# A change to a kernel

A Trainium2 kernel in raw Bass. Each change is traced through the code before it is run; then its result is given, and at the end why.

## The inputs

From the reference program:

~~~python
D_MODEL = 1024
BATCH = 1
SEQ = 512
DEPTH = 2
MEM_LEN = 256
D_FF = 2816
CONV_CH = 256
CONV_W = 31
SC_CH = 256
SC_W = 3
N_HEADS = 8
HEAD_DIM = 64
ATT_W = N_HEADS * HEAD_DIM
IDX_HEADS = 4
IDX_DIM = 64
TOPK_MAX = 256
Q_BLOCK = 128
ROPE_THETA = 10000.0
XA_HEADS = 4
XA_DIM = D_MODEL // XA_HEADS
MIX_W = CONV_CH + SC_CH + ATT_W
SPLIT_SIZES = (CONV_CH, CONV_CH,
               SC_CH, SC_CH, SC_CH,
               ATT_W, ATT_W, ATT_W,
               IDX_HEADS * IDX_DIM, IDX_DIM, IDX_HEADS)
N_IN = sum(SPLIT_SIZES)
SPLIT_POINTS = tuple(int(v) for v in np.cumsum(SPLIT_SIZES)[:-1])
IDX_SCALE = (IDX_HEADS ** -0.5) * (IDX_DIM ** -0.5)
RET_HEADS = 4
RET_QK_DIM = 64
RET_V_DIM = 128
RET_CHUNK = 128
DIFF_HEADS = 4
DIFF_HEAD_DIM = 64
DIFF_V_DIM = 2 * DIFF_HEAD_DIM
FFN_HIDDEN = ((int(math.ceil(8 * D_MODEL / 3)) + 255) // 256) * 256
NORM_EPS = 1e-6
RET_Q_W = RET_HEADS * RET_QK_DIM
RET_V_W = RET_HEADS * RET_V_DIM
DIFF_V_W = DIFF_HEADS * DIFF_V_DIM
def setup_inputs(seed=0):
    out = dict(first_inputs(seed))
    for name, value in second_inputs(seed + 1).items():
        if name != "x":
            out[name + "_2"] = value
    return out
def setup_inputs(seed=0):
    import zlib
    import numpy as np
    out = dict(_drawn_inputs(seed))
    spreads = {}
    factors = {'ffn1_norm': 3.291,
     'conf_ln_g': 4.903,
     'conf_ln_b': 4.841,
     'xa_norm': 8.0,
     'mem_norm': 8.0,
     'ffn2_norm': 5.337,
     'final_norm': 3.314,
     'ret_norm_2': 17.005,
     'diff_norm_2': 12.894,
     'ffn_norm_2': 2.979,
     'final_norm_2': 8.119}
    for name, (base, spread) in spreads.items():
        noise = np.random.default_rng([zlib.crc32(name.encode()), seed]).standard_normal(out[name].shape)
        drawn = base * np.exp(spread * noise) if base else spread * noise
        out[name] = __import__('jax').numpy.asarray(drawn.astype(out[name].dtype))
    for name, factor in factors.items():
        out[name] = (out[name] * factor).astype(out[name].dtype)
    return out
~~~

## The kernel

This version passes the check below. Parts that the changes do not touch are left out, as marked.

~~~python
import math
from contextlib import ExitStack, contextmanager
import numpy as np
import concourse.bass as bass
from concourse import mybir
F32 = mybir.dt.float32
F32R = mybir.dt.float32r
I32 = mybir.dt.int32
ACT = mybir.ActivationFunctionType
ALU = mybir.AluOpType
AX_X = mybir.AxisListType.X
P = 128
S = 512
D = 1024
F = 2816
KT = D // P
NQ = S // P
MEM = 256
RING = 4
CH = KT * P
BIG = 1e30
TAKEN = -3e38
EPS = 1e-6
LN_EPS = 1e-5
TAPS, SC_TAPS = 31, 3
TOPK = 128
ROUNDS = TOPK // 8
PAD, SC_PAD = TAPS - 1, SC_TAPS - 1
MADE, ADDED = 2 * TAPS, 2 * TAPS - 2
LOG_GAMMA = [math.log(1.0 - 2.0 ** (-5 - h)) for h in range(4)]
SLOPE = [2.0 ** (-8.0 * (h + 1) / 4) for h in range(4)]
LAM_INIT = [0.8 - 0.6 * math.exp(-0.3 * m) for m in range(2)]
TWO_PI = (6.28125, 0.0019350051879882812, 2 * math.pi - 6.28125 - 0.0019350051879882812)
ROUND = 1.5 * 2 ** 23
C_ID, C_ONE, C_ROT, C_DIST, C_NEG, C_DEC, C_BIG, C_INV = 0, 128, 256, 384, 896, 1408, 1920, 2048
C_N = C_INV + 1
G_FFN1, G_FINAL, G_MIX, G_XA, G_MEM, G_FFN2, G_ATTN2, G_FINAL2, G_FFNN2 = 0, 16, 24, 40, 56, 72, 88, 104, 112
G_DW, G_DWB = 128, 252
G_JOINT = 280
G_LNG, G_LNB, G_SC, G_RET, G_DIF = 256, 260, 264, 276, 278
G_N = 3 * P
# ... lines 42 to 45 left out
C_AV, C_AG, C_BG, C_CG, C_BH, C_Q, C_K, C_V = 3, 5, 7, 9, 11, 13, 17, 21
C_V2 = C_V + 2
IN2 = [12, 16, 20, 21, 13, 17, 22, 23, 14, 18, 0, 2, 15, 19, 4, 5, 1, 3, 6, 7, 8, 9, 10, 11]
D_Q, D_K, D_V = [0, 4, 8, 12], [1, 5, 9, 13], [2, 6]
R_Q, R_K, R_V, R_G = [10, 16], [11, 17], [14, 18], 20
VALUES2 = [c + e for c in D_V + R_V for e in range(2)]
ITEM0 = 4
R_SLOTS = [12, 13, 14, 15, 18, 19, 20, 21]
R_HEADS = {16: (0, 1), 22: (2, 3)}
R_BACK = {20: (0, 1)}
F_GROUPS = [(0, 8), (8, 8), (16, 6)]
F_TILES = F // P
N_FFN = 2 * F_TILES + KT * len(F_GROUPS)
O_MIX = N_FFN
O_OUT = O_MIX + len(IN1)
O_WQ = O_OUT + 8
O_KV = O_WQ + 8
O_WO = O_KV + 16
# ... lines 64 to 69 left out
FREE = -1
L2_AT = [2 * N_L1, 2 * N_L1 + N_L2]
assert all((n + c) % RING < 3 for n in L2_AT for c in D_V + R_V)
LAG = 3
ROPES, SCORES1, TRANS1, PV1, PVMM1 = 3, 32, 48, 12, 8
EARLY = 4
TAP_STEPS = range(7, 24)
def taps_at(c):
    n = len(TAP_STEPS)
    return range((c - TAP_STEPS[0]) * MADE // n, (c - TAP_STEPS[0] + 1) * MADE // n) if c in TAP_STEPS else range(0)
ROUNDS_AT = [0] * 3 + [2, 2, 1, 3, 3, 4, 3, 3, 3] + [2] * 4 + [1, 1, 1, 2, 5, 0]
LATE_ROUNDS = [0, 2, 4]
LATE_BLOCKS = {0: (0,), 1: (1,), 2: (2, 3)}
LATE_PARTS = (8, 9, 12, 14)
assert sum(ROUNDS_AT) + sum(LATE_ROUNDS) == 3 * ROUNDS
def rounds_before(p):
    return sum(ROUNDS_AT[:p])
WTILES = [0, 128, 384, 768]
# ... lines 88 to 104 left out
    def __init__(self, base, i=0):
        self.base, self.i = base, i
        self.slot, self.no, self.turn = base % RING, base + 4 * i, base // RING + i
    def plus(self, c):
        return At(self.base + c, self.i)
def swapped(n, c):
    return c if (n - c % 2) % RING < 3 else c ^ 1
class Chain:
    def __init__(self, sem):
        self.sem, self.base, self.k = sem, 0, 0
    def done(self, eng, ins):
        ins.then_inc(self.sem, 1)
        self.k += 1
        eng.wait_ge(self.sem, self.base + self.k)
    @contextmanager
    def loop(self, eng, start, end, per):
        base, k = self.base, self.k
        with eng.Fori(start, end) as i:
            self.base = base + (i - start) * per
            yield i
            assert self.k == k + per, f"per should be {self.k - k}"
        self.base, self.k = base, k + per * (end - start)
def two_blocks(nc, A, out):
    ctx = ExitStack()
    with ctx:
        def sb(name, shape, dt=F32):
            return ctx.enter_context(nc.sbuf_tensor(name, shape, dt))
        def sem(name):
            return ctx.enter_context(nc.semaphore(name))
        x = sb("x", [P, KT * S])
        raw = sb("raw", [P, RING, CH])
        w_hi, w_lo = sb("w_hi", [P, RING, CH], F32R), sb("w_lo", [P, RING, CH], F32R)
        const = sb("const", [P, C_N])
        par = sb("par", [P, G_N])
        cos_t, sin_t = sb("cos_t", [P, S]), sb("sin_t", [P, S])
# ... lines 140 to 142 left out
        with ExitStack() as operands:
            u_hi, u_lo, h_hi, h_lo = (
                operands.enter_context(nc.sbuf_tensor(n, [P, KT * S], F32R)) for n in ("u_hi", "u_lo", "h_hi", "h_lo"))
        spare = sb("spare", [P, 4 * KT * S])
        U_HI, U_LO, H_HI = 0, KT, 2 * KT
        bank = [ctx.enter_context(nc.psum_tensor(f"bank{i}", [P, S], F32)) for i in range(8)]
        def from_slot(n):
            return [bank[(n + i) % RING] for i in range(RING)] + bank[RING:]
        def two_slots(w, p, k):
            slots = slice(p.slot, p.slot + 2) if p.slot < 3 else slice(0, RING, 3)
            return w[:, slots, k * P:(k + 1) * P]
        def block_at(p, t, banks=None):
            o = banks[t // 2] if banks else bank[(p.slot + t // 2) % RING]
            return o[:, t % 2 * 2 * P:t % 2 * 2 * P + 2 * P]
        def view(at, n):
            return mem[:, at:at + n]
        def tile(t, k, n=1):
            if isinstance(k, int):
                return t[:, k * S:(k + n) * S]
            return t[:, bass.ds(k * S, n * S)]
        def col(k):
            return par[:, k:k + 1] if isinstance(k, int) else par[:, bass.ds(k, 1)]
        def f32(ap):
            return ap.bitcast(F32)
        ident, rot = const[:, C_ID:C_ID + P], const[:, C_ROT:C_ROT + P]
        ones = const[:, C_ONE:C_ONE + P]
        one = const[:, C_ONE:C_ONE + 1]
        y_buf = [view(13572, S), view(14084, S)]
        square, diag = y_buf
# ... lines 172 to 178 left out
        def pair_of(i):
            return early_s[i] if i < 3 else pair_s[i % 4]
# ... lines 181 to 220 left out
        neg_max = [small[:, i:i + 1] for i in range(8)]
        row_sum = [small[:, 8 + i:9 + i] for i in range(8)]
        row_inv = [small[:, 16 + i:17 + i] for i in range(8)]
        var, inv = small[:, 24:28], small[:, 28:32]
        ln_var, ln_inv = small[:, 32:36], small[:, 36:40]
        w_idx = small[:, 40:56]
        max8 = small[:, 56:64]
        d_var, r_var = small[:, 64:80], small[:, 80:96]
        minus_half = small[:, 96:112]
        neg_lam = small[:, 112:114]
        lam_s = small[:, 114:118]
        half_pi = small[:, 118:119]
        mem_var, mem_inv = small[:, 120:122], small[:, 122:124]
        j_var, j_inv = ln_var, ln_inv
        D_BANK = ((4, 5), (0, 1))
        V_BANK = (7, 4)
        R_BANK = (6, 5)
        I_BANK = (4, 5, 6, 7)
        S_BANK, T_BANK = (4, 5, 3), (6, 7)
        raw_in = [sem(f"raw_in{i}") for i in range(RING)]
        setup_in, x_landed, mem_landed, stored = sem("setup_in"), [sem(f"x_landed{t}") for t in range(NQ)], sem("mem_landed"), sem("stored")
        j_squared, j_diag_set, j_bc, j_set, z_rounded = (sem(n) for n in ("j_squared", "j_diag_set", "j_bc", "j_set", "z_rounded"))
        y_scaled = [sem(f"y_scaled{t}") for t in range(NQ)]
        first_in, par_in_set, x_squared = sem("first_in"), sem("par_in_set"), sem("x_squared")
        rounded = sem("rounded")
        split = sem("split")
        tiles = sem("tiles")
        taken = sem("taken")
        u_rounded, u_ready = sem("u_rounded"), sem("u_ready")
        sq_sum = sem("sq_sum")
        stat_mm, stat_var, stat_inv, stat_diag, stat_bc, rstd_set = (
            sem(n) for n in ("stat_mm", "stat_var", "stat_inv", "stat_diag", "stat_bc", "rstd_set"))
        x_set, x_tr = sem("x_set"), sem("x_tr")
        par_tr, par_set, tab_set, pool_set = sem("par_tr"), sem("par_set"), sem("tab_set"), sem("pool_set")
        tab_sin = sem("tab_sin")
        f_tanh, f_prod, f_rounded, f_ready = sem("f_tanh"), sem("f_prod"), sem("f_rounded"), sem("f_ready")
        rot_mm, roped, changed = sem("rot_mm"), sem("roped"), [sem(f"changed{i}") for i in range(2)]
        r_inv, p_early = sem("r_inv"), sem("p_early")
        k_low, sined, cosined = sem("k_low"), sem("sined"), sem("cosined")
        wi_tr, wi_set = sem("wi_tr"), sem("wi_set")
        idx_mm, idx_relu, idx_add = sem("idx_mm"), sem("idx_relu"), sem("idx_add")
        pads, a_tanh, a_glu = sem("pads"), sem("a_tanh"), sem("a_glu")
        tap_made, tap_added = sem("tap_made"), sem("tap_added")
        y_made, y_rounded, y_ready = sem("y_made"), sem("y_rounded"), sem("y_ready")
        v_mm, v_set = sem("v_mm"), sem("v_set")
        ln_mean, ln_cent, ln_sq, ln_mm, ln_v, ln_i, ln_d, ln_bc, ln_y, ln_z, ln_t = (
            sem(n) for n in ("ln_mean", "ln_cent", "ln_sq", "ln_mm", "ln_v", "ln_i", "ln_d", "ln_bc", "ln_y", "ln_z", "ln_t"))
        masked = sem("masked")
        s_mm, s_min, p_exp, p_norm, t_mm, t_set, pv_mm = (
            sem(n) for n in ("s_mm", "s_min", "p_exp", "p_norm", "t_mm", "t_set", "pv_mm"))
        o_rounded, o_ready = sem("o_rounded"), sem("o_ready")
        mem_sq, mem_v, mem_i, mem_n, mem_tr, gm_rounded, gm_ready = (
            sem(n) for n in ("mem_sq", "mem_v", "mem_i", "mem_n", "mem_tr", "gm_rounded", "gm_ready"))
        r_mm, r_dec, dec_set, rpv_mm, g_tanh, al_set = (
            sem(n) for n in ("r_mm", "r_dec", "dec_set", "rpv_mm", "g_tanh", "al_set"))
        d_squared, d_var_set, d_inv_set, d_scaled, d_tr = (
            sem(n) for n in ("d_squared", "d_var_set", "d_inv_set", "d_scaled", "d_tr"))
        r_squared, r_var_set, r_inv_set, r_scaled, r_tr, r_out, r_gated, r_rounded, r_ready = (
            sem(n) for n in ("r_squared", "r_var_set", "r_inv_set", "r_scaled", "r_tr", "r_out", "r_gated", "r_rounded", "r_ready"))
        chain_v, chain_a, chain_p = sem("chain_v"), sem("chain_a"), sem("chain_p")
        W = {n: A[n].rearrange("l (k p) n -> l p k n", p=P) for n in (
            "ffn1_w_gate", "ffn1_w_up", "ffn1_w_down", "w_in", "w_out", "xa_wq", "xa_wkv", "xa_wo",
            "ffn2_w_gate", "ffn2_w_up", "ffn2_w_down", "w_in_2", "w_out_2", "w_gate_2", "w_up_2", "w_down_2")}
        block = ctx.enter_context(nc.Block())
        @block.sync
        def _(sp_e):
            def load(p, w, l, k0, kn, c, width=P):
                sp_e.wait_ge(split, p.no + 1)
                dst = raw[:, p.slot, 0:kn * P].rearrange("p (k n) -> p k n", n=P)[:, :, 0:width]
                cols = slice(c, c + width) if isinstance(c, int) else bass.ds(c, width)
                sp_e.dma_start(dst, w[l, :, k0:k0 + kn, cols]).then_inc(raw_in[p.slot], 16)
            def load_ffn(n, l, gate, up, down, ahead=0):
                for f0, fn in F_GROUPS:
                    with sp_e.Fori(0 if f0 else ahead, fn // 2) as i:
                        for j in range(4):
                            load(At(n + j, i), W[up if j % 2 else gate], l, 0, KT, (i * 2 + (f0 + j // 2)) * P)
                    n = n + 2 * fn
                    with sp_e.Fori(0, 2) as i:
                        for j in range(4):
                            load(At(n + j, i), W[down], l, f0, fn, (i * 4 + j) * P)
                    n = n + 8
            def load_plain(n, l, name, chunks, first=0, values=False):
                with sp_e.Fori(0, chunks // 4) as i:
                    for j in range(4):
                        load(At(n + j, i), W[name], l, 0, KT, (i * 4 + (first + (swapped(n + j, j) if values else j))) * P)
            sp_e.dma_start(const[:, 0:2 * P], A["consts"][:, 0:2 * P]).then_inc(first_in, 16)
            sp_e.dma_start(par_in[0:2 * KT, 0:P], A["ffn1_norm"].rearrange("l (i c) -> (l i) c", c=P)).then_inc(first_in, 16)
            for t in range(NQ):
                sp_e.dma_start(x_in[:, t * D:(t + 1) * D], A["x"][0, t * P:(t + 1) * P, :]).then_inc(x_landed[t], 16)
# ... lines 310 to 326 left out
            for i, name in enumerate(("lambda_q1_2", "lambda_k1_2", "lambda_q2_2", "lambda_k2_2")):
                sp_e.dma_start(lam_in[:, i * P:(i + 1) * P],
                               A[name].rearrange("(o l) d -> o (l d)", o=1).to_broadcast([P, P])).then_inc(setup_in, 16)
            sp_e.dma_start(const[:, 2 * P:C_N], A["consts"][:, 2 * P:C_N]).then_inc(setup_in, 16)
            for l in range(2):
                n = L1_AT[l]
# ... lines 333 to 359 left out
        def _(pe):
            mm = nc.tensor.matmul
            def chunk(p, rhs_hi, rhs_lo, kn=KT, last=None, n=S, ks=None, order=None, to=None, after=None):
# ... lines 363 to 371 left out
                for k in ks:
# ... lines 373 to 378 left out
                    mm(o, w_hi[:, s, w], rhs_lo[:, r], start=False, stop=False)
                    ins = mm(o, w_lo[:, s, w], rhs_hi[:, r], start=False, stop=k == order[-1])
                if ks[-1] == order[-1]:
                    ins.then_inc(tiles, 1)
            def stat(q):
                pe.wait_ge(sq_sum, 8 * q)
                for t in range(NQ):
                    ins = mm(bank[7][:, t:t + 1], sumsq[:, t * P:(t + 1) * P], one, start=True, stop=True)
                if q == 8:
                    for t in range(NQ):
                        ins = mm(bank[7][:, NQ + t:NQ + t + 1], j_sum[:, t * P:(t + 1) * P], one, start=True, stop=True)
                ins.then_inc(stat_mm, 1)
            def spread(q):
                pe.wait_ge(stat_diag, q + 1)
                mm(bank[7][:, :], ones, diag, start=True, stop=True).then_inc(stat_bc, 1)
            def first_two(p, q, j, **kw):
                last = (u_ready, 8 * q + 8)
                if j == 0:
                    pe.wait_ge(u_ready, 8 * q + 6)
                chunk(p, u_hi, u_lo, last=last if j == 0 else None)
                if j == 0 and q and q != 8:
                    stat(q)
                if j == 1 and q and q != 8:
                    spread(q)
            def result_transpose(k):
                pe.wait_ge(z_rounded, k + 1)
                if k >= 2:
                    pe.wait_ge(x_set, 16 + k - 1)
                for t in range(NQ):
                    ins = nc.tensor.transpose(bank[4 + k % 2][:, t * P:(t + 1) * P], z_in[:, k * S + t * P:k * S + (t + 1) * P], ident)
                ins.then_inc(x_tr, 1)
# ... lines 410 to 443 left out
            def plain(at, chunks, hi, lo, n=S, last=None):
                if last is not None:
                    pe.wait_ge(last[0], last[1] - 2)
                    for j in range(4):
                        chunk(At(at + j), hi, lo, n=n, last=last if j == 0 else None)
                with pe.Fori(0 if last is None else 1, chunks // 4) as i:
                    for j in range(4):
                        chunk(At(at + j, i), hi, lo, n=n)
            def rotate(r0, r, n, src, rows=P):
                pe.wait_ge(taken, n + RING + 1)
                if r >= 2:
                    pe.wait_ge(roped, r0 + r - 1)
                mm(bank[R_BANK[r % 2]][0:rows, :], rot[0:rows, 0:rows], src[0:rows, :], start=True, stop=True).then_inc(rot_mm, 1)
            def transposes(e, src, blocks, to, width=P):
                for j in range(blocks):
                    ins = nc.tensor.transpose(bank[to][:, j * P:(j + 1) * P], src[:, j * P:(j + 1) * P], ident)
                ins.then_inc(e, 1)
            def values(p, hi, lo, blocks, outs, last, n=S, after=None):
# ... lines 462 to 467 left out
                for t, o in zip(blocks, outs):
                    for k in range(KT):
                        u = slice(k * n + t * P, k * n + (t + 1) * P)
                        mm(o, hi[:, u], two_slots(w_hi, p, k), start=k == 0, stop=False)
                        mm(o, hi[:, u], two_slots(w_lo, p, k), start=False, stop=False)
                        ins = mm(o, lo[:, u], two_slots(w_hi, p, k), start=False, stop=k == KT - 1)
                    if t == last:
# ... lines 475 to 477 left out
            def values_half(n, c, hi, lo, to=None, after=None):
                p, blocks = At(n - c % 2), (2, 3) if c % 2 else (0, 1)
                values(p, hi, lo, blocks, [block_at(p, t, to) for t in blocks], NQ - 1, after=after)
            pe.wait_ge(first_in, 32)
            nc.tensor.transpose(bank[3][:, 0:2 * KT], par_in[0:2 * KT, 0:P], const[0:2 * KT, C_ID:C_ID + 2 * KT]).then_inc(par_tr, 1)
            for t in range(NQ):
                pe.wait_ge(x_landed[t], 16)
# ... lines 485 to 491 left out
            for l in range(2):
                L = L1_AT[l]
# ... lines 494 to 496 left out
                for c in range(C_V2):
# ... lines 498 to 504 left out
                    if p == 1:
                        rotate(r0, 0, n0, y_buf[0], 64)
                        for t in range(NQ):
                            ins = nc.tensor.transpose(bank[7][:, 4 * t:4 * t + 4], y_buf[0][64:68, t * P:(t + 1) * P],
                                                      const[64:68, C_ID + 64:C_ID + 68])
                        ins.then_inc(wi_tr, 1)
                    if 1 <= p < 3:
# ... lines 512 to 524 left out
                def pv_pair(c):
                    pe.wait_ge(t_set, t0 + 8 * c + 8)
                    if c % 2 == 0:
                        pe.wait_ge(v_set, 10 * l + 3 + 3 * (c // 2))
                    if c:
                        pe.wait_ge(o_ready, PV1 * l + c)
                    for j in range(NQ):
                        for e in range(2):
                            at = j * S + 64 * (2 * c + e)
                            ins = mm(turned[2][64 * e:64 * e + 64, j * P:S], v_t[:, at:at + 64],
                                     pt[c % 2][e][:, j * S:j * 3 * P + S], start=j == 0, stop=j == NQ - 1)
                    ins.then_inc(pv_mm, 1)
# ... lines 537 to 632 left out
            for l in range(2):
                L = L2_AT[l]
# ... lines 635 to 638 left out
                def free_bank(c):
                    if c < 12:
                        return None
                    if c in (R_V[0] + 2, R_V[1] + 2):
                        pe.wait_ge(v_set, v0 + 8 + 3 * R_V.index(c - 2))
                        return FREE
                    return L + (c - 4 if c < 14 else c - 2)
                def blocks_of(c):
                    pe.wait_ge(taken, L + c + RING + 1)
                def d_scores(i):
                    h, t = divmod(i, NQ)
                    if t == 0:
                        blocks_of(D_K[h])
                    if i:
                        pe.wait_ge(s_min, s0 + i)
                    at = h % 2 * S
                    for j in range(2):
                        rows = slice(64 * j, 64 * j + 64)
                        ins = mm(bank[4 + j][:, 0:P * (t + 1)], dq_t[rows, at + t * P:at + (t + 1) * P],
                                 dk_t[rows, at:at + P * (t + 1)], start=True, stop=True)
                    ins.then_inc(s_mm, 1)
                def d_transposes(i):
                    pe.wait_ge(p_norm, s0 - EARLY * 2 + i + 1)
                    if i:
                        pe.wait_ge(t_set, t0 + i)
                    if i == 0:
                        blocks_of(4)
                    if i >= 6 and i % 4 == 2:
                        pe.wait_ge(o_ready, o0 + (i - 6) // 4 + 1)
                    transposes(t_mm, d_s[i % 4][0], i % 4 + 1, 6)
# ... lines 669 to 682 left out
                def d_back(h):
                    pe.wait_ge(d_scaled, 4 * l + h + 1)
                    pe.wait_ge(t_set, t0 + min(4 * h + 6, 16))
                    transposes(d_tr, d_z, NQ, 6)
# ... lines 687 to 699 left out
                def r_values(h):
                    e, x_ = divmod(h, 2)
                    pe.wait_ge(r_dec, 8 * l + 4 * e + 4)
                    blocks_of(R_V[e] + 1)
                    pe.wait_ge(v_set, v0 + 6 + 3 * (e + 1))
                    for t in range(NQ):
                        for j in range(t + 1):
                            ins = mm(r_bank[x_][:, t * P:(t + 1) * P], sd[x_][j][:, (t - j) * P:(t - j + 1) * P],
                                     rv_t[:, j * S + h * P:j * S + (h + 1) * P], start=j == 0, stop=j == t)
                    ins.then_inc(rpv_mm, 1)
                def r_back(h):
                    pe.wait_ge(r_scaled, 4 * l + h + 1)
                    pe.wait_ge(s_min, s0 + 16)
                    if h >= 2:
                        pe.wait_ge(r_out, 4 * l + h - 1)
                    transposes(r_tr, r_z[h % 2], NQ, 4 + h % 2)
# ... lines 716 to 751 left out
                def some(c, ks):
                    chunk(At(n0 + c), h_hi, h_lo, ks=ks, order=order)
# ... lines 754 to 777 left out
        def _(act):
            a = nc.scalar.activation
            chain = Chain(chain_a)
            def round_weights(p, ahead=RING):
                act.wait_ge(raw_in[p.slot], (p.turn + (1 + ahead // 4)) * 16)
                if ahead:
                    act.wait_ge(tiles, p.no + 1)
                a(w_hi[:, p.slot, :], raw[:, p.slot, :], ACT.Copy).then_inc(rounded, 1)
            def finish(q, k, gain):
                a(tile(u_hi, k), tile(x, k), ACT.Copy, scale=col(gain)).then_inc(u_rounded, 1)
            def keep_rstd(q):
                act.wait_ge(stat_bc, q + 1)
                a(rstd[:, :], bank[7][:, :], ACT.Copy).then_inc(rstd_set, 1)
            def step(p, more=True):
                if more:
                    round_weights(p)
            def ffn(n, q, f, gain, more=True, joint=False):
                for g, (f0, fn) in enumerate(F_GROUPS):
                    def pair(p, f_at, h_at):
                        step(p)
                        act.wait_ge(taken, p.no + RING + 1)
                        a(tanh_t, gate_t, ACT.Tanh, scale=0.5).then_inc(f_tanh, 1)
                        step(p.plus(1))
                        act.wait_ge(f_prod, F_TILES * f + f_at + 1)
                        a(tile(h_hi, h_at), gate_t, ACT.Copy).then_inc(f_rounded, 1)
# ... lines 803 to 817 left out
                    def down(p, k, more):
                        step(p, more)
                        if end:
                            act.wait_ge(taken, p.no + RING + 1)
                            finish(q + 1, k, gain + k)
                        if end and joint:
                            a(tile(j_sq, k), tile(x, k), ACT.Square, scale=col(G_FINAL + k)).then_inc(j_squared, 1)
# ... lines 825 to 834 left out
            def plain_finish(n, q, gain):
                with act.Fori(0, 2) as i:
                    for j in range(4):
                        step(At(n + j, i))
                        act.wait_ge(taken, At(n + j, i).no + RING + 1)
                        finish(q, i * 4 + j, i * 4 + (gain + j))
            def values_stored(v0, n, c, dst, scales, to=None, more=True):
                p = At(n - c % 2)
                if c % 2:
                    act.wait_ge(tiles, p.no + 2)
                else:
                    act.wait_ge(v_mm, v0 + c // 2 + 1)
                for t in (2,) if c % 2 else (0, 1):
                    at = t * S + c // 2 * 2 * P
                    a(dst[:, at:at + 2 * P], block_at(p, t, to), ACT.Copy, scale=scales[:, t:t + 1]).then_inc(v_set, 1)
                if c % 2 and more:
                    step(p)
                    step(p.plus(1))
# ... lines 853 to 872 left out
            for l in range(2):
                L = L1_AT[l]
# ... lines 875 to 1014 left out
            for l in range(2):
                L = L2_AT[l]
# ... lines 1017 to 1020 left out
                def decays(e):
                    if e:
                        act.wait_ge(r_dec, 8 * l + 4)
                    for x_ in range(2):
                        a(decay_t[x_], const[:, C_DEC:C_DEC + S], ACT.Exp, scale=LOG_GAMMA[2 * e + x_]).then_inc(dec_set, 1)
                def squares(src, junk, sums, e):
                    for t in range(NQ):
                        ins = a(junk[:, t * P:(t + 1) * P], src[:, t * P:(t + 1) * P], ACT.Square, accum_out=sums[:, t:t + 1])
                    ins.then_inc(e, 1)
                def scale_tokens(dst, src, by, e):
                    for t in range(NQ):
                        ins = a(dst[:, t * P:(t + 1) * P], src[:, t * P:(t + 1) * P], ACT.Copy, scale=by[:, t:t + 1])
                    ins.then_inc(e, 1)
                def d_copy(i):
                    act.wait_ge(t_mm, t0 + i + 1)
                    if i >= 4:
                        act.wait_ge(pv_mm, pv0 + i - 3)
                    a(d_pt[i % 4], bank[6][:, 0:P * (i % 4 + 1)], ACT.Copy).then_inc(t_set, 1)
                def d_exp(i):
                    act.wait_ge(s_min, s0 + i + 1)
                    for j in range(2):
                        p_ = d_s[i % 4][j]
                        ins = a(p_, p_, ACT.Exp, bias=neg_max[2 * (i % 4) + j], scale=-1.0, accum_out=row_sum[2 * (i % 4) + j])
                    ins.then_inc(p_exp, 1)
                def r_scale(h):
                    act.wait_ge(r_inv_set, 2 * l + h // 2 + 1)
                    scale_tokens(r_z[h % 2], turned[2 + h % 2], r_var[:, 4 * h:4 * h + 4], r_scaled)
                def r_copy(h):
                    act.wait_ge(r_tr, 4 * l + h + 1)
                    a(z_t[h], bank[4 + h % 2][:, :], ACT.Copy, scale=col(G_RET + l)).then_inc(r_out, 1)
                def r_round(h):
                    act.wait_ge(r_gated, 4 * l + h + 1)
                    a(tile(h_hi, h), z_t[h], ACT.Copy).then_inc(r_rounded, 1)
# ... lines 1054 to 1079 left out
                    for h in R_BACK.get(c, ()):
                        r_copy(h)
                    if i >= 7 and i % 4 == 3:
                        h = (i - 7) // 4
                        act.wait_ge(d_tr, 4 * l + h + 1)
                        a(tile(h_hi, 4 + h), bank[6][:, :], ACT.Copy, scale=col(G_DIF + l)).then_inc(o_rounded, 1)
                    if 0 <= i < 16:
                        d_exp(i)
                    if i >= 6 and i % 4 == 2:
                        h = (i - 6) // 4
                        act.wait_ge(d_inv_set, 4 * l + h + 1)
                        scale_tokens(d_z, bank[7], d_var[:, 4 * h:4 * h + 4], d_scaled)
                    if R_G <= c:
                        act.wait_ge(taken, L + c + RING + 1)
                        a(tanh_g[c % 2], gate_s[c - R_G], ACT.Tanh, scale=0.5).then_inc(g_tanh, 1)
                    if c == R_SLOTS[0] - 2:
                        decays(0)
                    if c == R_SLOTS[4] - 1:
                        decays(1)
                    if c == 23:
                        r_round(0)
                    if c in VALUES2 and c % 2:
                        step(At(L + c - 1))
                        step(At(L + c))
                r_round(1)
                for h in (2, 3):
                    r_copy(h)
                for h in (2, 3):
                    r_round(h)
                plain_finish(L + O2_OUT, 9 + 2 * l, G_FFNN2 + 8 * l)
                ffn(L + O2_FFN, 9 + 2 * l, 4 + l, G_ATTN2 + 8 * (l + 1), more=l == 0)
            act.wait_ge(stat_inv, 13)
            act.wait_ge(x_set, 24)
            for t in range(2):
                yt = y_out[:, t * D:(t + 1) * D]
                a(yt, yt, ACT.Copy, scale=inv[:, t:t + 1]).then_inc(y_scaled[t], 1)
        @block.vector
        def _(v):
            tt, ts, stt = nc.vector.tensor_tensor, nc.vector.tensor_scalar, nc.vector.scalar_tensor_tensor
            chain = Chain(chain_v)
            def rest_of_weights(p, ahead=RING):
                v.wait_ge(rounded, p.no + ahead + 1)
                tt(w_lo[:, p.slot, :], raw[:, p.slot, :], f32(w_hi[:, p.slot, :]), ALU.subtract).then_inc(split, 1)
            def rest(dst_hi, dst_lo, src, scale, e):
                stt(dst_lo, src, scale, f32(dst_hi), ALU.mult, ALU.subtract).then_inc(e, 1)
            def scaled(dst, p, factor=1.0, src=None):
                v.wait_ge(tiles, p.no + 1)
                stt(dst, (src or bank[p.slot])[:, :], factor, rstd[:, :], ALU.mult, ALU.mult).then_inc(taken, 1)
            def values_taken(v0, n, c, dst, scales, to=None, more=True):
                p, at = At(n - 1), 3 * S + c // 2 * 2 * P
                v.wait_ge(tiles, p.no + 2)
                v.wait_ge(v_set, v0 + c // 2 * 3 + 3)
                ts(dst[:, at:at + 2 * P], block_at(p, 3, to), scales[:, 3:4], None, ALU.mult).then_inc(taken, 2)
                if more:
                    rest_of_weights(p)
                    rest_of_weights(p.plus(1))
            def make_diag(values, to, e):
                for t in range(NQ):
                    ins = ts(to[:, t * P:(t + 1) * P], ident, values[:, t:t + 1], None, ALU.mult)
                ins.then_inc(e, 1)
            def norm_scale(q):
                v.wait_ge(stat_mm, q)
                ins = ts(var, bank[7][:, 0:NQ], 1.0 / D, EPS, ALU.mult, ALU.add)
                if q == 8:
                    chain.done(v, ins)
                    chain.done(v, nc.vector.reciprocal(j_var, var))
                    chain.done(v, stt(j_var, bank[7][:, NQ:2 * NQ], 1.0 / D, j_var, ALU.mult, ALU.mult))
                    ins = ts(j_var, j_var, EPS, None, ALU.add)
                ins.then_inc(stat_var, 1)
                v.wait_ge(stat_inv, q + 1)
                if q == 8:
                    chain.done(v, tt(j_inv, j_inv, inv, ALU.mult))
                make_diag(j_inv if q == 8 else inv, diag, stat_diag)
                if q == 8:
                    make_diag(inv, j_diag, j_diag_set)
            def finish(q, k, gain):
                v.wait_ge(u_rounded, k + 8 * q + 1)
                rest(tile(u_hi, k), tile(u_lo, k), tile(x, k), col(gain), u_ready)
            def residual(p, k, factor):
                v.wait_ge(tiles, p.no + 1)
                stt(tile(x, k), bank[p.slot][:, :], factor, tile(x, k), ALU.mult, ALU.add).then_inc(taken, 1)
            def result(k):
                v.wait_ge(x_tr, 8 + k + 1)
                nc.vector.tensor_copy(y_out.rearrange("p (t d) -> p t d", t=NQ)[:, :, k * P:(k + 1) * P],
                                      bank[4 + k % 2][:, :].rearrange("p (t n) -> p t n", n=P)).then_inc(x_set, 1)
            def ffn(n, q, f, gain, factor, more=True):
                for g, (f0, fn) in enumerate(F_GROUPS):
                    def gate(p, f_at):
                        if f_at is not None:
                            v.wait_ge(f_ready, F_TILES * f + (f_at - 1) + 1)
                        v.wait_ge(tiles, p.no + 1)
                        tt(gate_t, bank[p.slot][:, :], rstd[:, :], ALU.mult).then_inc(taken, 1)
                    def up(p, f_at, h_at):
                        v.wait_ge(tiles, p.no + 1)
                        tt(up_t, bank[p.slot][:, :], rstd[:, :], ALU.mult).then_inc(taken, 1)
                        v.wait_ge(f_tanh, F_TILES * f + f_at + 1)
                        chain.done(v, stt(gate_t, tanh_t, 1.0, gate_t, ALU.add, ALU.mult))
                        tt(gate_t, gate_t, up_t, ALU.mult).then_inc(f_prod, 1)
                        rest_of_weights(p)
                        v.wait_ge(f_rounded, F_TILES * f + f_at + 1)
                        rest(tile(h_hi, h_at), tile(h_lo, h_at), gate_t, 1.0, f_ready)
# ... lines 1181 to 1214 left out
            def plain_finish(n, q, gain):
                with v.Fori(0, 2) as i:
                    for j in range(4):
                        residual(At(n + j, i), i * 4 + j, 1.0)
                        rest_of_weights(At(n + j, i))
                        finish(q, i * 4 + j, i * 4 + (gain + j))
            def normalise(i, p, s_at):
                v.wait_ge(p_exp, s_at + 1)
                chain.done(v, nc.vector.reciprocal(row_inv[i % 4], row_sum[i % 4]))
                ts(p, p, row_inv[i % 4], None, ALU.mult).then_inc(p_norm, 1)
# ... lines 1225 to 1233 left out
            v.wait_ge(x_squared, NQ)
            ts(var, var, 1.0 / D, EPS, ALU.mult, ALU.add).then_inc(stat_var, 1)
            v.wait_ge(stat_inv, 1)
            make_diag(inv, diag, stat_diag)
            v.wait_ge(setup_in, 16 * 6)
            chain.done(v, nc.vector.tensor_copy(ang, pos_i))
            chain.done(v, ts(ang, ang, const[:, C_INV:C_INV + 1], None, ALU.mult))
            chain.done(v, ts(turns, ang, 1.0 / (2 * math.pi), ROUND, ALU.mult, ALU.add))
            chain.done(v, ts(turns, turns, ROUND, None, ALU.subtract))
            chain.done(v, stt(ang, turns, -TWO_PI[0], ang, ALU.mult, ALU.add))
            chain.done(v, stt(ang, turns, -TWO_PI[1], ang, ALU.mult, ALU.add))
            stt(cos_t[:, :], turns, -TWO_PI[2], ang, ALU.mult, ALU.add).then_inc(tab_set, 1)
            v.wait_ge(tab_sin, 1)
            chain.done(v, stt(cos_t[:, :], sin_t[:, :], -2.0, sin_t[:, :], ALU.mult, ALU.mult))
            chain.done(v, ts(cos_t[:, :], cos_t[:, :], 1.0, None, ALU.add))
            stt(sin_t[:, :], sin_t[:, :], 2.0, cos_half, ALU.mult, ALU.mult).then_inc(tab_set, 1)
            for i in range(2):
                pr = lam_in[:, 2 * i * P:(2 * i + 1) * P]
                chain.done(v, tt(pr, pr, lam_in[:, (2 * i + 1) * P:(2 * i + 2) * P], ALU.mult))
                ins = nc.vector.tensor_reduce(lam_s[:, 2 * i:2 * i + 2], pr.rearrange("p (l d) -> p l d", l=2), AX_X, ALU.add)
                if i == 0:
                    chain.done(v, ins)
# ... lines 1256 to 1258 left out
            for l in range(2):
                chain.done(v, ts(neg_lam[:, l:l + 1], neg_lam[:, l:l + 1], -LAM_INIT[l], None, ALU.add))
            v.wait_ge(par_tr, 2)
            chain.done(v, nc.vector.tensor_copy(par[:, 2 * KT:G_N], bank[6][:, 2 * KT:G_N]))
# ... lines 1263 to 1268 left out
            for l in range(2):
                L = L1_AT[l]
# ... lines 1271 to 1273 left out
                def rotary(p, dst, factor=1.0, rows=P):
                    at = At(n0 + p)
                    v.wait_ge(tiles, at.no + 1)
                    tt(y_buf[p % 2][0:rows, :], bank[at.slot][0:rows, :], rot_s[0:rows, :], ALU.mult)
                    if rows < P:
                        tt(y_buf[0][64:68, :], bank[at.slot][64:68, :], rstd[64:68, :], ALU.mult)
                    stt(dst[0:rows, :], bank[at.slot][0:rows, :], factor, rot_c[0:rows, :], ALU.mult, ALU.mult).then_inc(taken, 1)
                def combine(r, p, dst, factor=1.0, rows=P):
                    v.wait_ge(rot_mm, 3 * l + r + 1)
                    v.wait_ge(taken, n0 + p + RING + 1)
                    stt(dst[0:rows, :], bank[R_BANK[r % 2]][0:rows, :], factor, dst[0:rows, :], ALU.mult, ALU.add).then_inc(roped, 1)
                def sine_and_cosine(p, factor=1.0):
                    at = At(n0 + p)
                    v.wait_ge(tiles, at.no + 1)
                    tt(y_buf[p % 2], bank[at.slot][:, :], rot_s, ALU.mult).then_inc(sined, 1)
                    stt(bank[at.slot][:, :], bank[at.slot][:, :], factor, rot_c, ALU.mult, ALU.mult).then_inc(cosined, 1)
                def combine_halves(p, dst, factor):
                    v.wait_ge(changed[p % 2], 64 * (4 * l + (p - C_Q) // 2 + 1))
                    v.wait_ge(cosined, 8 * l + p - C_Q + 1)
                    stt(dst, halves[p % 2], factor, bank[At(n0 + p).slot][:, :], ALU.mult, ALU.add).then_inc(taken, 1)
                def top_rounds(first, last):
                    for n in range(first, min(last, 3 * ROUNDS)):
                        w = work[1 + n // ROUNDS]
                        chain.done(v, nc.vector.max(max8, w))
                        chain.done(v, nc.vector.match_replace(w, max8, w, TAKEN))
# ... lines 1299 to 1327 left out
                def rounds():
                    top_rounds(rounds_before(p), rounds_before(p + 1))
                for c in range(C_V2):
# ... lines 1331 to 1358 left out
                    if 3 <= p < 6:
                        for i in range(4 * p - 12, 4 * p - 8):
# ... lines 1361 to 1364 left out
                            n = P * (t + 1)
                            base = work[t] if h else const[:, C_NEG + S - n:C_NEG + S]
                            stt(work[t], relu_t[i % 2][:, 0:n], w_idx[:, 4 * t + h:4 * t + h + 1], base, ALU.mult, ALU.add)\
                                .then_inc(idx_add, 1)
                        v.wait_ge(idx_add, 12 * l + 4 * p - 8)
                    if p in (C_AG, C_AG + 1):
                        i = p - C_AG
                        v.wait_ge(a_tanh, 2 * l + i + 1)
                        ap = a_pad[i][:, PAD:]
                        stt(ap, y_buf[p % 2], 1.0, ap, ALU.add, ALU.mult).then_inc(a_glu, 1)
                        v.wait_ge(a_glu, 4 * l + i + 1)
                    if p >= 3:
                        rounds()
                def mask_of(t):
                    ts(work[t], work[t], TAKEN / 2, BIG, ALU.is_gt, ALU.mult).then_inc(masked, 1)
                s0, t0 = SCORES1 * l, TRANS1 * l
                for i in range(16 + LAG + 4):
                    if i == 5:
                        values_taken(10 * l, n0 + C_V2 + 1, 3, v_t, inv, more=False)
                    if i < 16:
# ... lines 1385 to 1389 left out
                        if 0 < i < 4:
                            v.wait_ge(masked, 3 * l + t)
                        mask = work[t] if t else const[:, C_BIG:C_BIG + P]
                        for e in range(2):
                            ins = nc.vector.tensor_tensor_reduce(
                                pair_of(i)[e][:, 0:n], turned[D_BANK[i % 2][e]][:, 0:n], mask, 1.0, BIG,
                                ALU.add, ALU.min, neg_max[2 * b + e])
                        ins.then_inc(s_min, 1)
                    if 1 <= i < 17:
# ... lines 1399 to 1424 left out
                    if i == 7:
                        v.wait_ge(ln_mean, l + 1)
                        for c in range(2):
                            stt(conv[c], turned[3][:, :], -1.0 / 256, conv[c], ALU.mult, ALU.add).then_inc(ln_cent, 1)
                    if i == 10:
                        v.wait_ge(ln_mm, l + 1)
                        ts(ln_var, turned[3][:, 0:NQ], 1.0 / 256, LN_EPS, ALU.mult, ALU.add).then_inc(ln_v, 1)
                    if i == 11:
                        v.wait_ge(ln_i, l + 1)
# ... lines 1434 to 1438 left out
                    if i in (16, 17):
                        c = i - 16
                        v.wait_ge(ln_t, 2 * l + c + 1)
                        stt(conv[c], y_buf[c], 1.0, conv[c], ALU.add, ALU.mult).then_inc(a_glu, 1)
                    if i in (18, 19):
                        c = i - 18
# ... lines 1445 to 1499 left out
            for l in range(2):
                L = L2_AT[l]
# ... lines 1502 to 1506 left out
                def take2(c):
                    at, src = At(L + c), bank[6] if c == 4 else turned[c % 4] if c < 12 else x_bank[c % 2]
                    if c in D_Q:
                        scaled(tile(dq_t, D_Q.index(c) % 2), at, -0.125, src)
                    elif c in D_K:
                        scaled(tile(dk_t, D_K.index(c) % 2), at, 1.0, src)
                    elif c in R_Q:
                        scaled(tile(rq_t, R_Q.index(c)), at, 1.0, src)
                    elif c in R_K:
                        scaled(tile(rk_t, R_K.index(c)), at, 0.125, src)
                    else:
                        scaled(gate_s[c - R_G], at, 1.0, src)
                def d_reduce(i):
                    h, t = divmod(i, NQ)
                    n = P * (t + 1)
                    if t == 0:
                        chain.done(v, stt(bias_t, const[:, C_DIST:C_DIST + S], SLOPE[h], const[:, C_NEG:C_NEG + S],
                                          ALU.mult, ALU.subtract))
                    if i >= 4:
                        v.wait_ge(t_mm, t0 + i - 3)
                    v.wait_ge(s_mm, s0 + i + 1)
                    for j in range(2):
                        ins = nc.vector.tensor_tensor_reduce(
                            d_s[t][j], bank[4 + j][:, 0:n], bias_t[:, S - n:S], 1.0, 2 * BIG, ALU.add, ALU.min, neg_max[2 * t + j])
                    ins.then_inc(s_min, 1)
                def d_normalise(i):
                    b = i % 4
                    p0, p1 = d_s[b]
                    r0_, r1_ = row_inv[2 * b], row_inv[2 * b + 1]
                    v.wait_ge(p_exp, s0 + i + 1)
                    chain.done(v, nc.vector.reciprocal(small[:, 16 + 2 * b:18 + 2 * b], small[:, 8 + 2 * b:10 + 2 * b]))
                    chain.done(v, ts(r1_, r1_, neg_lam[:, l:l + 1], None, ALU.mult))
                    chain.done(v, ts(p1, p1, r1_, None, ALU.mult))
                    stt(p0, p0, r0_, p1, ALU.mult, ALU.add).then_inc(p_norm, 1)
                def r_decay(r):
                    e, j = divmod(r, NQ)
                    if j == 0:
                        v.wait_ge(dec_set, 4 * l + 2 * e + 2)
                        if e:
                            v.wait_ge(rpv_mm, 4 * l + 2)
                    v.wait_ge(r_mm, 8 * l + r + 1)
                    for x_ in range(2):
                        ins = tt(sd[x_][j], r_bank[x_][:, 0:S - j * P], decay_t[x_][:, 0:S - j * P], ALU.mult)
                    ins.then_inc(r_dec, 1)
                def variance(sums, e):
                    ts(sums, sums, 1.0 / P, EPS, ALU.mult, ALU.add).then_inc(e, 1)
                def gate(h):
                    v.wait_ge(g_tanh, 4 * l + h + 1)
                    chain.done(v, stt(gate_s[h], tanh_g[h % 2], 1.0, gate_s[h], ALU.add, ALU.mult))
                def gated(h):
                    v.wait_ge(r_out, 4 * l + h + 1)
                    stt(z_t[h], z_t[h], 0.5, gate_s[h], ALU.mult, ALU.mult).then_inc(r_gated, 1)
                def r_rest(h):
                    v.wait_ge(r_rounded, 4 * l + h + 1)
                    rest(tile(h_hi, h), tile(h_lo, h), z_t[h], 1.0, r_ready)
# ... lines 1562 to 1619 left out
            v.wait_ge(stat_mm, 12)
            ts(var, bank[7][:, 0:NQ], 1.0 / D, EPS, ALU.mult, ALU.add).then_inc(stat_var, 1)
            v.wait_ge(stat_inv, 13)
            v.wait_ge(x_set, 24)
            for t in range(2, NQ):
                yt = y_out[:, t * D:(t + 1) * D]
                ts(yt, yt, inv[:, t:t + 1], None, ALU.mult).then_inc(y_scaled[t], 1)
        @block.gpsimd
        def _(pool):
            tt, ts = nc.gpsimd.tensor_tensor, nc.gpsimd.tensor_scalar
            chain = Chain(chain_p)
            def add_square(k):
                chain.done(pool, tt(square, tile(x, k), tile(x, k), ALU.mult))
                tt(sumsq, sumsq, square, ALU.add).then_inc(sq_sum, 1)
            def clear_sum():
                chain.done(pool, nc.gpsimd.memset(sumsq, 0.0))
            def squares(n, q):
                pool.wait_ge(taken, n + RING + 1)
                clear_sum()
                if q == 8:
                    chain.done(pool, nc.gpsimd.memset(j_sum, 0.0))
                with chain.loop(pool, 0, 2, 8 if q == 8 else 4) as i:
                    for j in range(4):
                        if q == 8:
                            pool.wait_ge(j_squared, i * 4 + (j + 1))
                            chain.done(pool, tt(j_sum, j_sum, tile(j_sq, i * 4 + j), ALU.add))
                        pool.wait_ge(taken, At(n + j, i).no + RING + 1)
                        if j:
                            pool.wait_ge(sq_sum, 8 * (q - 1) + 4 * i + (j - 1) + 1)
                        add_square(i * 4 + j)
                    pool.wait_ge(sq_sum, 8 * (q - 1) + 4 * i + 4)
            def norm_inv(q):
                pool.wait_ge(stat_var, q + 1)
                if q == 8:
                    chain.done(pool, tt(j_inv, j_var, minus_half[:, 0:NQ], ALU.pow))
                tt(inv, var, minus_half[:, 0:NQ], ALU.pow).then_inc(stat_inv, 1)
            nc.gpsimd.memset(par_in[:, 2 * P:3 * P], 0.0).then_inc(pool_set, 1)
            nc.gpsimd.memset(minus_half, -0.5).then_inc(pool_set, 1)
            nc.gpsimd.memset(half_pi, math.pi / 2).then_inc(pool_set, 1)
            pool.wait_ge(pool_set, 3)
            norm_inv(0)
            for l in range(2):
                L = L1_AT[l]
                turned = from_slot(L + O_OUT)
                squares(L + N_FFN - 8, 4 * l + 1)
                r0, n0 = ROPES * l, L + O_MIX
                norm_inv(4 * l + 1)
                for i in range(2):
                    ins = nc.gpsimd.memset(a_pad[i][:, 0:PAD], 0.0)
                ins.then_inc(pads, 1)
                for c in range(4, N_IN1):
                    for n in taps_at(c):
                        if n < 2:
                            continue
                        pool.wait_ge(tap_made, MADE * l + n + 1)
                        if n >= 4:
                            pool.wait_ge(tap_added, ADDED * l + n - 3)
                        tt(conv[n % 2], conv[n % 2], tap_t[n % 4], ALU.add).then_inc(tap_added, 1)
                pool.wait_ge(taken, n0 + C_Q + RING)
                pool.wait_ge(tap_added, ADDED * (l + 1))
                for c in range(2):
                    g = G_SC + 2 * SC_TAPS * l + c
                    chain.done(pool, ts(yb_t[c], c_pad[c][:, 0:S], col(g), None, ALU.mult))
                    for j in (1, 2):
                        chain.done(pool, ts(sc_t, c_pad[c][:, j:j + S], col(g + 2 * j), None, ALU.mult))
                        chain.done(pool, tt(yb_t[c], yb_t[c], sc_t, ALU.add))
                    tt(yb_t[c], yb_t[c], b_gate[c], ALU.mult).then_inc(y_made, 1)
                    pool.wait_ge(y_made, 2 * l + c + 1)
                for c in range(2):
                    pool.wait_ge(ln_cent, 2 * l + c + 1)
                    tt(y_buf[c], conv[c], conv[c], ALU.mult).then_inc(ln_sq, 1)
                pool.wait_ge(ln_v, l + 1)
                tt(ln_inv, ln_var, minus_half[:, 0:NQ], ALU.pow).then_inc(ln_i, 1)
                squares(L + O_OUT, 4 * l + 2)
                norm_inv(4 * l + 2)
                pool.wait_ge(mem_sq, 2 * l + 2)
                chain.done(pool, ts(mem_var, mem_var, 1.0 / D, EPS, ALU.mult, ALU.add))
                tt(mem_inv, mem_var, minus_half[:, 0:2], ALU.pow).then_inc(mem_i, 1)
                squares(L + O_WO, 4 * l + 3)
# ... lines 1699 to 1701 left out
            for l in range(2):
                L = L2_AT[l]
# ... lines 1704 to 1706 left out
                def power(var_, c, ready, count, e):
                    pool.wait_ge(ready, count)
                    tt(var_[:, c], var_[:, c], minus_half[:, c], ALU.pow).then_inc(e, 1)
                for h in range(2):
# ... lines 1711 to 1719 left out
INPUTS = [
# ... lines 1721 to 1726 left out
def kernel(**inputs):
    import concourse.bacc as bacc
    from concourse.bass_utils import run_bass_kernel_spmd as run
    nc = bacc.Bacc("TRN2", target_bir_lowering=False, num_devices=1)
    arrays = {f"in_{name}": np.ascontiguousarray(inputs[name]) for name in INPUTS}
    arrays["in_consts"] = constants()
    aps = {name[3:]: nc.dram_tensor(name, a.shape, mybir.dt.from_np(a.dtype), kind="ExternalInput").ap()
           for name, a in arrays.items()}
    out = nc.dram_tensor("out", (1, S, D), F32, kind="ExternalOutput").ap()
    two_blocks(nc, aps, out)
    r = run(nc, [arrays], core_ids=[0])
    return r.results[0]["out"]
~~~

## The check

Each version is built for the chip and then run in the instruction-level simulator with its race detector on. The run must end, and the outputs must be finite and agree with the reference within bounds. A version can fail by a data race, a semaphore race, a deadlock, NaN or inf, wrong values, a read of memory that it has not written, or a refusal by the build. The simulator fills memory that was never written with NaN and refuses most reads of bytes that still belong to an earlier tile.

## Change 1, to the kernel above

~~~diff
--- before.py
+++ after.py
@@ -256,6 +256,7 @@
         f_tanh, f_prod, f_rounded, f_ready = sem("f_tanh"), sem("f_prod"), sem("f_rounded"), sem("f_ready")
         rot_mm, roped, changed = sem("rot_mm"), sem("roped"), [sem(f"changed{i}") for i in range(2)]
         r_inv, p_early = sem("r_inv"), sem("p_early")
+        dsplit, dsp2 = sem("dsplit"), sem("dsp2")
         k_low, sined, cosined = sem("k_low"), sem("sined"), sem("cosined")
         wi_tr, wi_set = sem("wi_tr"), sem("wi_set")
         idx_mm, idx_relu, idx_add = sem("idx_mm"), sem("idx_relu"), sem("idx_add")
@@ -1656,6 +1657,11 @@
             nc.gpsimd.memset(par_in[:, 2 * P:3 * P], 0.0).then_inc(pool_set, 1)
             nc.gpsimd.memset(minus_half, -0.5).then_inc(pool_set, 1)
             nc.gpsimd.memset(half_pi, math.pi / 2).then_inc(pool_set, 1)
+            nc.gpsimd.memset(f32(w_lo[:, 3, :]), 0.0).then_inc(dsplit, 1)
+            pool.wait_ge(dsplit, 1)
+            pool.wait_ge(first_in, 32)
+            nc.gpsimd.dma_start(w_lo[:, 3, 0:128], const[:, 0:128], accum_op=ALU.add).then_inc(dsp2, 16)
+            pool.wait_ge(dsp2, 16)
             pool.wait_ge(pool_set, 3)
             norm_inv(0)
             for l in range(2):
~~~

### Trace

1. Hunk 1 creates two semaphores, `dsplit` and `dsp2`. Hunk 2 adds, on Pool after the three startup memsets, a memset of `f32(w_lo[:, 3, :])`, a wait for `dsplit` 1, and a wait for `first_in` 32. It then adds a Pool DMA accumulating `const[:, 0:128]` into `w_lo[:, 3, 0:128]`, and a wait for `dsp2` 16. `pool.wait_ge(pool_set, 3)` and `norm_inv(0)` follow.

2. Are the operands legal? The memset is on SBUF, which Pool may write. `w_lo` is [128, 4, 1024] F32R, so slot 3 is 1024 elements per partition, viewed as float32. The DMA is SBUF to SBUF with 128 partitions by 128 elements on both sides. The DMA page of the Trainium skill puts accumulate and cast on the GpSimd queue, and says a float32r destination always casts. The queue is therefore right. Whether the builder accepts accumulate together with that cast, the Trainium skill does not say, so this stays a small refusal risk.

3. Are the DMA's sources written? `first_in` gets 16 from the load of `const[:, 0:2 * P]` and 16 from the load of `par_in`. The wait for 32 needs both in full, so columns 0:128 have landed. The later const load writes `2 * P:C_N`, which is disjoint. The destination's old bytes come from the memset, and `dsplit` 1 is its completion. The read side closes.

4. Can it hang? `dsplit` reaches 1 from the memset. `first_in` is raised by unconditional sync DMAs, and PE already waits on it. `dsp2` reaches 16 from the one DMA. No other engine waits on the new names. Pool is delayed before `norm_inv(0)`, which needs `stat_var` 1 from Vector. Nothing printed before `first_in` depends on Pool apart from `pool_set`, whose three memsets are issued before the new waits. No cycle appears.

5. Who else touches `w_lo[:, 3, :]`? Vector does, in `rest_of_weights`: `v.wait_ge(rounded, p.no + ahead + 1)`, then the subtract into `w_lo[:, p.slot, :]`, then `split` +1. For the first ring with `ahead` 0, chunk 3 has slot 3 and waits for `rounded` 4. `rounded` comes from Scalar after `raw_in[3]` 16. With `ahead` 0, Scalar skips the `tiles` wait. Nothing in that chain (sync load, `raw_in`, `rounded`) is raised by Pool after the new DMA. PE then reads `w_lo[:, s, w]` in `chunk`.

6. Does any later edge from Pool order it? After `dsp2` 16, Pool's first signal is `stat_inv` +1 in `norm_inv(0)`. Vector meets it at `v.wait_ge(stat_inv, 1)`, just after `stat_var` is raised. If chunk 3's subtract stands after that line, it follows the DMA and is safe. If it stands before, nothing orders the two writers.

7. Where does the first ring's subtract stand? The call is in an omitted part: either the lines before `v.wait_ge(x_squared, NQ)` or those after the table work. The printed lines between go from `make_diag(inv, diag, stat_diag)` straight to `v.wait_ge(setup_in, 16 * 6)`, the angle chain, the lambda work and `par_tr` 2. They hold no `rest_of_weights`. The setup is arranged for an early start: `first_in`, `par_tr` 1 and columns 0:16 of `par` are kept apart from the rest, which is copied only at `par_tr` 2. Gains and u can thus be made before the tables. The rstd from `stat_inv` is needed only when banks are taken, not to start matmuls. That suggests the first weights are split before the `stat_inv` wait, but no printed line proves it.

8. What would happen in that placement? Pool's memset and DMA and Vector's subtract on slot 3 have no path either way. The values might survive, since weights arrive after the x loads and the Pool work is short, but the race detector goes by ordering. On later trips, slot 3 is rewritten long after `stat_inv` 1, so only the first use is exposed.

9. Would values be damaged in the safe placement? The subtract overwrites all 1024 elements of slot 3 before PE reads them, so the identity left there has no effect. `const` is only read.

10. Weighing: reads, counts and waits close. The exposed point is the first write of `w_lo` slot 3 by Vector against Pool's memset and accumulate DMA, closed only if that write follows `stat_inv` 1. The startup layout points to it coming earlier, so the forecast is a data race. Second is a pass by the `stat_inv` edge, third a refusal of the accumulate into float32r.

Verdict before the run: it fails with a data race (chance of passing: 37 in 100).

### Result

The version failed with a data race.

~~~text
RaceCondition: Single-core race (core 0)
WRITE(w_lo) without proper synchronization with prior op WRITE(w_lo) which is Pool instruction #8, but this WRITE is only synchronized with Pool instructions through #4.
Prior Instruction I-26738 :  PL Memset out=[dt.float32@w_lo_set+3072:[[4096, 128], [1, 1024]]] mode=Const constant=0  update:S[dsplit]++1
Current Instruction I-20178 : DVE TensorTensor wait:S[rounded]>=4 out=[dt.float32r@w_lo_set+3072:[[4096, 128], [1, 1024]]] in=[dt.float32@raw_set+3072:[[4096, 128], [1, 1024]], dt.float32@w_hi_set+3072:[[4096, 128], [1, 1024]]] op=AluOpType.subtract  update:S[split]++1
~~~

## Trying a fix

Step 10 found it: Vector's I-20178, waiting only for `rounded` 4, overwrites `w_lo` slot 3, unordered after Pool's memset I-26738 (#8; Vector is synchronized through #4). A `dsp2` 16 wait in `rest_of_weights` for slot 3 must cover memset and DMA.

~~~diff
--- before.py
+++ after.py
@@ -1120,4 +1120,6 @@
             chain = Chain(chain_v)
             def rest_of_weights(p, ahead=RING):
+                if p.slot == 3:
+                    v.wait_ge(dsp2, 16)
                 v.wait_ge(rounded, p.no + ahead + 1)
                 tt(w_lo[:, p.slot, :], raw[:, p.slot, :], f32(w_hi[:, p.slot, :]), ALU.subtract).then_inc(split, 1)
~~~

The DMA is issued after `dsplit` 1, so its `dsp2` 16 orders both the memset and the accumulate before Vector's subtract. Pool reaches it needing only `dsplit` and `first_in`, so no cycle appears; later slot 3 waits are already met. PE's reads are likely ordered through `split`. What remains is a fault in the accumulate into float32r that this race may have hidden, a modest risk. Chance of passing: 88 in 100.

The patched version passed the check.

The run confirms that the race is gone, that no deadlock follows and that the outputs hold, though the patched version was not run on a chip. It cures the fault and keeps the whole change. It gives up overlap between Pool's accumulate and Vector's first subtract into slot 3; later slot 3 calls repeat a wait already met. By the printed code the same test in `round_weights`, with the wait on Scalar, would also order it, through `rounded`; that was not run. That PE is ordered through `split` rests on left-out lines.

## Why change 1 failed

Two engines writing the same bytes need a semaphore path between the two writes, because each engine runs its own instruction stream. Before the change no printed Pool line writes slot 3 of `w_lo`, so Vector's waits had no Pool write to cover.

On a chip the engines are also unsynchronized. A memset or accumulate landing after the subtract would corrupt slot 3, though the subtract waits for a weight load, so harm is likely rare. Not run on a chip.

The trace in hindsight. The forecast was right. Step 5 decided it by following Vector's wait back through Scalar and `raw_in`. Steps 6 and 7 rested on left-out lines for the place of the first ring's subtract; the message settles that it stands before `v.wait_ge(stat_inv, 1)`, since that wait would have ordered it after the memset. The message names the memset alone; by the code the accumulate DMA was a second unordered writer. The patched version settles step 2's doubt: the build accepts the accumulate into `w_lo`. It also supports step 4's finding of no cycle, though with one more waiter on `dsp2`.

To carry over. When a startup write to a ring slot is added on another engine, trace the first trip of the slot's existing writer back through its waits, and require a path between the two writes, from the completion of whichever comes first; waiting on one's own semaphore by itself orders nobody else.
